# A change to a kernel

A Trainium2 kernel in raw Bass. Each change is traced through the code before it is run; then its result is given, and at the end why.

## The inputs

From the reference program:

~~~python
D_MODEL = 1024
BATCH = 1
SEQ = 1024
DEPTH = 2
DEC_BATCH = 8
DEC_SEQ = 4
PAST_LEN = 4096
PAGE_SIZE = 128
N_A_LAYERS = DEPTH // 2
N_B_LAYERS = DEPTH - N_A_LAYERS
D_CONV = D_MODEL
CONV_A_WIDTH = 31
HEAD_DIM = 64
N_HEADS = D_MODEL // HEAD_DIM
D_FF = ((8 * D_MODEL // 3 + 127) // 128) * 128
FFN_CONV_WIDTH = 3
Q_BLOCK = 128
SB_BIAS_INIT = -6.0
EPS = 1e-6
kernel_name = "yoco_conformer_stickbreaking_step"
_drawn_inputs = setup_inputs
def setup_inputs(seed: int = 0) -> dict:
    key = jax.random.key(seed)
    ks = iter(jax.random.split(key, 40))
    f32 = jnp.float32
    n_pages = PAST_LEN // PAGE_SIZE
    n_used = DEC_BATCH * n_pages
    n_pool = n_used + max(n_used // 4, 1)
    hd = N_HEADS * HEAD_DIM
    def nrm(shape, scale):
        return jax.random.normal(next(ks), shape, f32) * scale
    def gain(shape):
        return 1.0 + nrm(shape, 0.02)
    x_prompt = nrm((BATCH, SEQ, D_MODEL), 1.0)
    x_sample = nrm((DEC_BATCH, DEC_SEQ, D_MODEL), 1.0)
    state_conv_a = nrm((N_A_LAYERS, DEC_BATCH, CONV_A_WIDTH - 1, D_CONV), 0.5)
    state_ffn_conv = nrm((DEPTH, DEC_BATCH, FFN_CONV_WIDTH - 1, D_FF), 1.0)
    cache_k = nrm((n_pool, PAGE_SIZE, N_HEADS, HEAD_DIM), 1.0)
    cache_v = nrm((n_pool, PAGE_SIZE, N_HEADS, HEAD_DIM), 1.0)
    perm = jax.random.permutation(next(ks), n_pool)
    page_table = perm[:n_used].reshape(DEC_BATCH, n_pages).astype(jnp.int32)
    return {
        'x_prompt': x_prompt,
        'x_sample': x_sample,
        'state_conv_a': state_conv_a,
        'state_ffn_conv': state_ffn_conv,
        'cache_k': cache_k,
        'cache_v': cache_v,
        'page_table': page_table,
        'norm_mix_pre': gain((DEPTH, D_MODEL)),
        'norm_mix_post': gain((DEPTH, D_MODEL)),
        'norm_ffn_pre': gain((DEPTH, D_MODEL)),
        'norm_ffn_post': gain((DEPTH, D_MODEL)),
        'conv_w_glu': nrm((N_A_LAYERS, D_MODEL, 2 * D_CONV), D_MODEL ** -0.5),
        'conv_b_glu': nrm((N_A_LAYERS, 2 * D_CONV), 0.02),
        'conv_w_dw': nrm((N_A_LAYERS, CONV_A_WIDTH, D_CONV), CONV_A_WIDTH ** -0.5),
        'conv_b_dw': nrm((N_A_LAYERS, D_CONV), 0.02),
        'conv_ln_g': gain((N_A_LAYERS, D_CONV)),
        'conv_ln_b': nrm((N_A_LAYERS, D_CONV), 0.02),
        'conv_w_out': nrm((N_A_LAYERS, D_CONV, D_MODEL), D_CONV ** -0.5),
        'conv_b_out': nrm((N_A_LAYERS, D_MODEL), 0.02),
        'kv_norm': gain((D_MODEL,)),
        'w_k': nrm((D_MODEL, hd), D_MODEL ** -0.5),
        'w_v': nrm((D_MODEL, hd), D_MODEL ** -0.5),
        'w_q': nrm((N_B_LAYERS, D_MODEL, hd), D_MODEL ** -0.5),
        'w_o': nrm((N_B_LAYERS, hd, D_MODEL), hd ** -0.5),
        'sb_bias': SB_BIAS_INIT + nrm((N_B_LAYERS, N_HEADS), 0.1),
        'ffn_w_gate': nrm((DEPTH, D_MODEL, D_FF), D_MODEL ** -0.5),
        'ffn_w_up': nrm((DEPTH, D_MODEL, D_FF), D_MODEL ** -0.5),
        'ffn_w_dw': nrm((DEPTH, FFN_CONV_WIDTH, D_FF), FFN_CONV_WIDTH ** -0.5),
        'ffn_w_down': nrm((DEPTH, D_FF, D_MODEL), D_FF ** -0.5),
    }
def setup_inputs(seed=0):
    import zlib
    import numpy as np
    out = dict(_drawn_inputs(seed))
    spreads = {}
    factors = {'norm_ffn_post': 3.723, 'kv_norm': 2.83}
    for name, (base, spread) in spreads.items():
        noise = np.random.default_rng([zlib.crc32(name.encode()), seed]).standard_normal(out[name].shape)
        drawn = base * np.exp(spread * noise) if base else spread * noise
        out[name] = __import__('jax').numpy.asarray(drawn.astype(out[name].dtype))
    for name, factor in factors.items():
        out[name] = (out[name] * factor).astype(out[name].dtype)
    return out
~~~

## The kernel

This version passes the check below. Parts that the changes do not touch are left out, as marked.

~~~python
from contextlib import ExitStack
import concourse.bass as bass
from concourse import mybir
F32 = mybir.dt.float32
F32R = mybir.dt.float32r
I32 = mybir.dt.int32
ALU = mybir.AluOpType
ACT = mybir.ActivationFunctionType
ds = bass.ds
P = 128
D = 1024
KB = D // P
NP = 1024
DB, DQ = 8, 4
NS = DB * DQ
T = NP + NS
TT = NP // P
# ... lines 18 to 20 left out
ST = CW - 1
# ... lines 22 to 26 left out
NH = T // 2
HP1 = NP - NH
CH = [(0, 352), (352, 352), (704, 352)]
CW2 = NH // 2
(V_MIX_PRE, V_MIX_POST, V_FFN_PRE, V_FFN_POST, V_BGLU, V_BDW, V_LNG, V_LNB, V_BOUT, V_KV, V_DW) = (
    0, 2, 4, 6, 8, 10, 11, 12, 13, 14, 15)
NV = V_DW + CW
RING = 2
PE_TAPS = (10, 10, 10, 10, 10, 10, 10, 16)
EV = 16
# ... lines 37 to 39 left out
def yoco_step(nc, ins, outs):
# ... lines 41 to 47 left out
    ROW = 4 * T
    H_AT, AR_AT = base, base + KB * ROW
    WT_AT = AR_AT + 30 * ROW
    TB_AT = WT_AT + 6 * 4096
    SM_AT = TB_AT + 4 * ROW
    small = [SM_AT]
    def at(name, shape, dt, offset):
        return nc.alloc_sbuf_tensor_at(name, shape, dt, offset=offset)
# ... lines 56 to 62 left out
    hT = at("hT", [P, KB, T], F32, H_AT)
    xh = at("xh", [P, KB, T], F32R, AR_AT)
    xl = at("xl", [P, KB, T], F32R, AR_AT + 8 * ROW)
# ... lines 66 to 69 left out
    srow = at("srow", [120, 2, D], F32, AR_AT + 18 * ROW)
    WIN = ST + NP + 2
    UW = WIN + DB * (ST + DQ)
    UP = (UW + 7) // 8 * 8
    u = [at(f"u{j}", [P, UP], F32, O2 + j * 4 * UP) for j in range(2)]
    stA = at("stA", [P, KB, DB * ST], F32, O2 + 8 * UP)
# ... lines 76 to 80 left out
    def bench(name, n, shape=(P, NH)):
        return at(name, list(shape), F32, TB_AT + n * SL)
    xl32 = at("xl32", [P, KB, T], F32, AR_AT + 8 * ROW)
    frow0 = at("frow0", [19, FF], F32, AR_AT + 20 * ROW)
    junk = [at(f"junk{j}", [P, D], F32, TB_AT + 4096 * j) for j in range(2)]
# ... lines 86 to 104 left out
    tok = [at(f"tok{j}", [P, 5, P], F32, TB_AT + 2 * SL + j * 2560) for j in range(2)]
    aT = at("aT", [P, KB, T], F32, H_AT)
# ... lines 107 to 142 left out
    spot[0] = max(spot[0], AR_AT + 16 * ROW)
    kr = [stack(f"kr{j}", [P, D]) for j in range(KR)]
    vr = [stack(f"vr{j}", [P, D]) for j in range(VR - 2)] + late[1]
    kp, qp, vp = ([stack(f"{n}0", sh), late[0][i]] for i, (n, sh) in enumerate((("kp", [P, NP]), ("qp", [P, NP]), ("vp", [P, TT, P]))))
    assert spot[0] <= AR_AT + 30 * ROW, spot[0] - AR_AT - 30 * ROW
    rest = [at(f"rest{hh}", [P, 512], F32, TB_AT + 12416 + hh * 2048) for hh in range(2)]
    beta = [at(f"beta{hh}", [P, 512], F32, TB_AT + 4224 + hh * 2048) for hh in range(2)]
    wq = [at(f"wq{hh}", [P, 512], F32, TB_AT + 8320 + hh * 2048) for hh in range(2)]
    wt = [at(f"wt{hh}", [P, 512], F32, TB_AT + hh * 2048) for hh in range(2)]
# ... lines 152 to 154 left out
    later = at("later", [P, 512], F32, WT_AT + 6144)
    sq = [at(f"sq{k}", [P, T], F32, AR_AT + (8 + k) * ROW) for k in range(KB)]
    raw = [at(f"raw{j}", [P, KB, P], F32, WT_AT + j * 4096) for j in range(RING)]
    whi = [at(f"whi{j}", [P, KB, P], F32R, WT_AT + 8192 + j * 4096) for j in range(RING)]
    wlo = [at(f"wlo{j}", [P, KB, P], F32R, WT_AT + 16384 + j * 4096) for j in range(RING)]
    tmp = [at(f"tmp{j}", [P, T], F32, TB_AT + j * ROW) for j in range(2)]
    acc = at("acc", [P, T], F32, TB_AT + 2 * ROW)
    sig = at("sig", [P, T], F32, TB_AT)
    val = at("val", [P, T], F32, TB_AT + ROW)
    diag0 = at("diag0", [P, 10, P], F32, TB_AT + 2 * ROW)
    diag1 = at("diag1", [P, 6, P], F32, TB_AT + 2 * ROW + 5120)
    diag2 = at("diag2", [P, 8, P], F32, O2 + 8 * UP + 7680 + 1536 + 1088)
    spread = at("spread", [P, T], F32, TB_AT + 2 * ROW)
    rs = at("rs", [P, T], F32, TB_AT + 3 * ROW)
    GW = 2 + HP1 + DB * 6
    GP = (GW + 7) // 8 * 8
    gx = [at(f"gx{j}", [P, GP], F32, TB_AT + j * 4 * GP) for j in range(2)]
    CV = TB_AT + 8 * GP
    cv = [at(f"cv{j}", [P, NH], F32, CV + j * 4 * NH) for j in range(2)]
    gel = at("gel", [P, NH], F32, CV + 8 * NH)
    assert CV + 12 * NH <= TB_AT + 6 * SL
    ident = tiny("ident", [P, P])
    mean1 = tiny("mean1", [P, P])
    rs_x = at("rs_x", [P, NH], F32, small[0])
    om = tiny("om", [P, 256])
    oc = tiny("oc", [P, DB, HD])
    wz = at("wz", [P, KB, EV], F32, small[0] - 3072)
    ring_e = [acc1, rs_x]
# ... lines 183 to 187 left out
    vec = tiny("vec", [P, KB, NV])
# ... lines 189 to 194 left out
    with ExitStack() as ctx:
        PS = ctx.enter_context(nc.psum_tensor("PS", [P, 8, 512], F32))
        def sem(name):
            return ctx.enter_context(nc.semaphore(name))
# ... lines 199 to 201 left out
        x_sq, x_rt, x_rs, x_dg, x_sp, st_pe, st_a = (sem(f"load_{x}") for x in (
# ... lines 203 to 206 left out
        w_hi, w_lo, w_used = sem("weights_hi_made"), sem("weights_lo_made"), sem("weights_used")
        ps_a = sem("psum_read_act")
        n_sq, n_mean, n_rt, n_rs = (sem(f"norm_{x}") for x in ("squares", "mean", "root", "scale"))
# ... lines 210 to 212 left out
        n_t, n_hi, n_lo = sem("scaled"), sem("scaled_hi"), sem("scaled_lo")
        p_t, p_h = sem("post_scaled"), sem("residual_added")
        tr_pe, tr_v = sem("transposed"), sem("transposes_read_dve")
        g_sig, g_ev, g_u, g_win, g_dg, g_tap, g_cin, g_cv, g_tr, g_tre, g_dve, g_out, g_of, g_ut = (sem(f"glu_{x}") for x in (
            "sigmoid", "value_copied", "u", "window_states", "diagonals", "tap_sums", "tap_sums_copied", "conv", "state_transposed",
            "state_read", "vector_step", "state_stored", "state_buffer_free", "state_gathered"))
        g_z, g_wz, g_fa, g_sd = (sem(f"glu_{x}") for x in ("neighbours_added", "paired_taps", "first_taps", "samples_summed"))
        l_m, l_xc, l_t, l_dg, l_rs, l_z, l_sq = (sem(f"ln_{x}") for x in ("mean", "centred", "scaled", "diagonal", "scale_spread", "sums_cleared", "squares_paired"))
        f_cv, f_gel, f_p, f_hi, f_lo, f_v, f_st, f_ft = (sem(f"ffn_{x}") for x in (
            "conv", "gelu", "product", "product_hi", "product_lo", "vector_step", "rows_transposed", "rows_read"))
# ... lines 223 to 244 left out
        block = ctx.enter_context(nc.Block())
# ... lines 246 to 248 left out
        def ps(s, c, w):
            return PS[:, 3 * s + c, 0:w]
        first, uses, at_t, released, done_by = {}, {}, 0, [], {"act": 0, "dve": 0, "gate": 0}
        ffn_order = [f"{x}{{0}}{h}" for h in (0, 1) for x in ("up", "down")]
        for name in (["glu", "out00", "out01"] + [x.format(0) for x in ffn_order] + ["kv0", "kv1", "q0", "q1", "out10", "out11"]
# ... lines 254 to 257 left out
            for by in {"glu": [], "out": ["act"] * 8, "up": ["gate" if name[-1] == "0" else "act", "dve"] * FB, "down": ["act"] * 8, "kv": ["act"] * 16,
# ... lines 259 to 272 left out
        def load_tile(sp, t, b, src, nb):
            sp.wait_ge(w_lo, t + 1)
# ... lines 275 to 277 left out
        def split_hi(act, t, turn, b):
            act.wait_ge(w_raw[b], 16 * (turn + 1))
            act.wait_ge(w_used, t + 1)
            nc.scalar.copy(whi[b][:], raw[b][:]).then_inc(w_hi, 1)
        def split_lo(dve, t, b):
            dve.wait_ge(w_hi, t + 1)
            nc.vector.tensor_tensor(wlo[b][:], raw[b][:], whi[b][:].bitcast(F32), ALU.subtract).then_inc(w_lo, 1)
        def product(pe, t, b, s, nb, k0, hi, lo, chunks, start, stop, split=None):
            pe.wait_ge(w_lo, t + 3)
            for k in range(nb):
                if split is not None:
                    pe.wait_ge(n_lo, KB * split + k + 1)
                for wt, x in ((whi, hi), (whi, lo), (wlo, hi)):
                    for c, (c0, w) in enumerate(chunks):
                        mm = nc.tensor.matmul(ps(s, c, w), wt[b][:, k, :], x[:, k0 + k, c0:c0 + w],
                                              start=start and k == 0 and wt is whi and x is hi,
                                              stop=stop and k == nb - 1 and wt is wlo)
            mm.then_inc(w_used, 1)
        vec_rows = [(V_MIX_PRE, A["norm_mix_pre"], 2), (V_MIX_POST, A["norm_mix_post"], 2),
# ... lines 297 to 301 left out
        def load_sp(sp):
# ... lines 303 to 308 left out
            sp.wait_ge(x_sp, 2)
# ... lines 310 to 317 left out
        def load_pool(pool):
            for t, v in ((ident, 0.0), (mean1, 1.0 / D), (std, 1.0), (eps, EPS), (eps_k, EPS * 2.0 ** -20), (ssum, 1.0)):
# ... lines 320 to 325 left out
            nc.gpsimd.affine_select(out=ident[:], in_=ident[:], compare_op=ALU.not_equal, fill=1.0, base=0,
# ... lines 327 to 331 left out
        def load_pe(pe):
            def turned(t):
                n = P if t < TT else NS
                pe.wait_ge(ld_x[t], 16)
                if X_AFTER[t] is not None:
                    pe.wait_ge(tr_v, X_AFTER[t] + 1)
                for k in range(KB):
                    mm = nc.tensor.transpose(PS[:, X_BANK[t] + k // 4, (k % 4) * P:(k % 4) * P + n],
                                             xtok[0:n, t, k * P:(k + 1) * P], ident[0:n, 0:n])
                mm.then_inc(tr_pe, 1)
            def scales(part):
                pe.wait_ge(x_dg, part + 1)
                pe.wait_ge(tr_v, (1, EARLY)[part])
                if part == 0:
                    pe.wait_ge(g_wz, 1)
                for c in (2 * part, 2 * part + 1):
                    mm = nc.tensor.matmul(PS[:, 4 + c, 0:CW2], mean1[:], spread[:, CW2 * c:CW2 * c + CW2], start=True, stop=True)
                mm.then_inc(x_sp, 1)
# ... lines 350 to 353 left out
            for k in range(KB):
                mm = nc.tensor.transpose(PS[:, 4, k * NV:(k + 1) * NV], vrow[:, k * P:(k + 1) * P], ident[0:NV, 0:NV])
            mm.then_inc(st_pe, 1)
# ... lines 357 to 361 left out
        def load_act(act):
            for r, src, n in vec_rows:
                act.dma_start(vrow[r:r + n, :], src).then_inc(ld_v, 16)
            act.wait_ge(cst, 2)
            table("sqrt_and_others")
            for t in range(TT + 1):
                n = P if t < TT else NS
                act.wait_ge(ld_x[t], 16)
                if t >= 2:
                    act.wait_ge(x_sq, t - 1)
                nc.scalar.activation(junk[t % 2][0:n, :], xtok[0:n, t, :], ACT.Square, accum_out=ssum[0:n, t:t + 1]).then_inc(x_sq, 1)
                for a, b in ((0, EARLY), (EARLY, TT + 1)):
# ... lines 374 to 385 stand in the diff
                dve.wait_ge(tr_pe, t + 1)
                j = X_BANK[t]
                nc.vector.tensor_copy(hT[:, :, t * P:t * P + n],
                                      PS[:, j:j + 2, :].rearrange("p c (a n) -> p (c a) n", a=4)[:, :, 0:n]).then_inc(tr_v, 1)
            def inverse_roots(part, a, b):
                dve.wait_ge(x_rt, part + 1)
                nc.vector.reciprocal(std[:, a:b], std[:, a:b]).then_inc(x_rs, 1)
                dve.wait_ge(x_rs, part + 1)
                full_ = min(b, TT)
                ins_ = nc.vector.tensor_tensor(spread[:, a * P:full_ * P].rearrange("p (t n) -> p t n", n=P),
                                               bass.AP(ident, 0, [(P, P), (0, full_ - a), (1, P)]),
                                               bass.AP(std, a, [(10, P), (1, full_ - a), (0, P)]), ALU.mult)
                if b > TT:
                    ins_ = nc.vector.tensor_scalar(spread[:, NP:T], ident[:, 0:NS], std[:, TT:TT + 1], None, ALU.mult)
                ins_.then_inc(x_dg, 1)
            dve.wait_ge(cst, 2)
            for t in range(EARLY):
                turned(t)
            dve.wait_ge(st_pe, 1)
            nc.vector.tensor_copy(vec[:, :, :], PS[:, 4, 0:KB * NV].rearrange("p (k v) -> p k v", k=KB)).then_inc(g_wz, 1)
            inverse_roots(0, 0, EARLY)
            turned(EARLY)
            turned(EARLY + 1)
            dve.wait_ge(g_wz, 1)
            nc.vector.tensor_tensor(wz[:, :, 0:EV - 1], vec[:, :, V_DW:V_DW + 2 * EV - 2:2], vec[:, :, V_DW + 1:V_DW + 2 * EV - 2:2], ALU.add)
            nc.vector.tensor_copy(wz[:, :, EV - 1], vec[:, :, V_DW + CW - 1]).then_inc(g_wz, 1)
# ... lines 412 to 428 stand in the diff
            for m in range(1, KB):
                load_tile(sp, 2 * m, 0, cols(w_glu, KB + m), KB)
                load_tile(sp, 2 * m + 1, 1, cols(w_glu, m), KB)
        def glu_pe(pe):
# ... lines 433 to 439 stand in the diff
                if m >= 1:
                    pe.wait_ge(g_cin, m)
                for j in range(PE_TAPS[m]):
                    a = EV - PE_TAPS[m] + j
                    mm = nc.tensor.matmul(PS[:, 6, :], diag(m, j), pair_sums(m)[:, a:a + 512], start=j == 0, stop=j == PE_TAPS[m] - 1)
                mm.then_inc(g_tap, 1)
            def states(m):
                pe.wait_ge(g_ut, m + 1)
                if m >= 1:
                    pe.wait_ge(g_tre, m)
                else:
                    pe.wait_ge(f_ft, 1)
                nc.tensor.transpose(PS[0:ST, 7, 0:P], ut[:, 0:ST], ident[:, :])
                for j in range(2):
                    mm = nc.tensor.transpose(PS[0:120, 7, (j + 1) * P:(j + 2) * P],
                                             ut[:, ST + 120 * j:ST + 120 * j + 120], ident[:, :])
                mm.then_inc(g_tr, 1)
            def state_rows(r):
                pe.wait_ge(ld_s, 48)
                if r == 1:
                    pe.wait_ge(st_a, 1)
                for k in range(4 * r, 4 * r + 4):
                    for j in range(2):
# ... lines 463 to 472 stand in the diff
                if m == 0:
                    pe.wait_ge(st_a, 2)
                    ffn_rows_pe(pe, 0, frow0, 7)
                if m == KB - 1:
                    ln_pe_mean(pe, 0, KB - 2)
                taps(m)
                if m + 1 < KB:
                    gate_or_value(m + 1, 1)
                states(m)
        def table(name):
            nc.scalar.preload_act_table_set(name)
        def windows(m):
            return u[m % 2][:, WIN:UW].rearrange("p (b w) -> p b w", b=DB)
        def diag(m, j):
            if m % 2 == 0:
                return diag0[:, j, :]
            if j >= 14:
                return diag0[:, j - 14, :]
            return diag1[:, j, :] if j < 6 else diag2[:, j - 6, :]
        def second(m, n0, n1):
# ... lines 493 to 510 stand in the diff
                    act.wait_ge(g_u, m)
                for c, (c0, w) in enumerate(CH):
                    ins_ = nc.scalar.activation(sig[:, c0:c0 + w], ps(0, c, w), ACT.Sigmoid, bias=vec[:, m, V_BGLU + 1:V_BGLU + 2])
                ins_.then_inc(g_sig, 1)
            def value(m):
                act.wait_ge(w_used, 2 * m + 4)
                if m >= 1:
                    act.wait_ge(g_u, m)
                for c, (c0, w) in enumerate(CH):
                    ins_ = nc.scalar.activation(val[:, c0:c0 + w], ps(1, c, w), ACT.Identity, bias=vec[:, m, V_BGLU:V_BGLU + 1])
                ins_.then_inc(g_ev, 1)
            def tails(m):
# ... lines 523 to 526 left out
                nc.scalar.copy(ut[:, 0:ST], u[m % 2][:, NP:NP + ST])
                nc.scalar.copy(ut[:, ST:ST + DB * ST].rearrange("p (b s) -> p b s", b=DB),
                               windows(m)[:, :, DQ:DQ + ST]).then_inc(g_ut, 1)
            def first_taps(m):
                us = u[m % 2]
                if m < KB - 1:
                    act.wait_ge(g_sd, m + 1)
                    nc.scalar.activation(mT[:, m, NP:T], mT[:, m, NP:T], ACT.Identity, bias=vec[:, m, V_BDW:V_BDW + 1])
                else:
                    act.wait_ge(g_u, m + 1)
                    act.wait_ge(g_cv, m)
                    act.wait_ge(g_tap, m)
                nc.scalar.activation(second(m, 0, 513), us[:, 0:1025:2], ACT.Copy, scale=vec[:, m, V_DW:V_DW + 1]).then_inc(g_fa, 1)
                nc.scalar.activation(mT[:, m, 0:NP:2], us[:, 1:1024:2], ACT.Copy, scale=vec[:, m, V_DW + 1:V_DW + 2]).then_inc(g_fa, 1)
            def taps_out(m):
                act.wait_ge(g_tap, m + 1)
                if m == KB - 1:
                    act.wait_ge(g_cv, m)
                nc.scalar.activation(mT[:, m, 1:NP:2], PS[:, 6, :], ACT.Identity, bias=vec[:, m, V_BDW:V_BDW + 1]).then_inc(g_cin, 1)
            def states_out(m):
                act.wait_ge(g_tr, m + 1)
                if m >= 1:
# ... lines 549 to 572 stand in the diff
                if m + 1 < KB:
                    gate(m + 1)
                    split_hi(act, 2 * m + 4, m + 2, 0)
                if m == 0:
                    act.wait_ge(f_st, 1)
# ... lines 578 to 586 stand in the diff
                states_out(m)
                if m + 2 < KB:
                    states_in(m + 2)
        def glu_pool(pool):
            for m in range(KB):
                pool.wait_ge(g_tre, m + 1)
                pool.dma_start(oc_p[0, 0][:, m * P:(m + 1) * P], ustg[0:ST, 0, :]).then_inc(g_out, 16)
                for j in range(2):
                    pool.dma_start(oc_s[0].rearrange("b s d -> (b s) d")[120 * j:120 * j + 120, m * P:(m + 1) * P],
                                   ustg[:, j + 1, :]).then_inc(g_out, 16)
                pool.wait_ge(g_out, 48 * (m + 1))
                pool.sem_inc(g_of, 1)
        def glu_dve(dve):
            steps = [0]
            def then(ins_):
                steps[0] += 1
                ins_.then_inc(g_dve, 1)
            def own(n=0):
                dve.wait_ge(g_dve, steps[0] - n)
            def samples(m, prods):
                win = bass.AP(u[m % 2], WIN, [(UP, P), (ST + DQ, DB), (1, DQ), (1, CW)])
                wv = bass.AP(vec, m * NV + V_DW, [(KB * NV, P), (0, DB), (0, DQ), (1, CW)])
                dve.wait_ge(g_win, m + 1)
                dve.wait_ge(g_u, m + 1)
                then(nc.vector.tensor_tensor(prods.rearrange("p (b q w) -> p b q w", b=DB, q=DQ), win, wv, ALU.mult))
                own()
                smp = mT[:, m, NP:T]
# ... lines 614 to 616 left out
                else:
                    then(red)
                    own()
                    nc.vector.tensor_scalar(smp, smp, vec[:, m, V_BDW:V_BDW + 1], None, ALU.add).then_inc(g_sd, 1)
            split_lo(dve, 2, 0)
            for m in range(KB):
# ... lines 623 to 625 left out
                if m >= 2:
                    dve.wait_ge(g_tap, m - 1)
                    dve.wait_ge(g_ut, m - 1)
                nc.vector.tensor_tensor(us[:, ST:ST + NP], val[:, 0:NP], sig[:, 0:NP], ALU.mult)
                nc.vector.tensor_tensor(windows(m)[:, :, ST:ST + DQ], val[:, NP:T].rearrange("p (b q) -> p b q", b=DB),
                                        sig[:, NP:T].rearrange("p (b q) -> p b q", b=DB), ALU.mult).then_inc(g_u, 1)
                if m < KB - 1:
                    split_lo(dve, 2 * m + 3, 1)
# ... lines 634 to 637 left out
                if m == KB - 1:
                    dve.wait_ge(g_tap, m)
# ... lines 640 to 642 left out
                def tap_into(d, src, w):
                    then(nc.vector.scalar_tensor_tensor(out=d, in0=src, scalar=w, in1=d, op0=ALU.mult, op1=ALU.add))
                def weight(tap):
                    return vec[:, m, V_DW + tap:V_DW + tap + 1]
                n = EV - PE_TAPS[m]
                for a in range(EV):
                    paired = a - (EV - 1 - n)
# ... lines 650 to 657 left out
                    if 2 <= a < EV - 1:
                        own(1)
                    if 1 <= a < EV - 1:
                        tap_into(odd, us[:, 2 * a + 1:2 * a + 1024:2], weight(2 * a + 1))
                    if 0 <= paired < n:
# ... lines 663 to 667 left out
                        tap_into(both, pair_sums(m)[:, paired:paired + 512], wz[:, m, paired:paired + 1])
                    if a == 5 and 2 * m + 4 < first["out00"] + 2:
                        split_lo(dve, 2 * m + 4, 0)
# ... lines 671 to 676 left out
                nc.vector.scalar_tensor_tensor(out=odd, in0=odd, scalar=vec[:, m, V_BDW:V_BDW + 1], in1=even[:, 0:512],
                                               op0=ALU.add, op1=ALU.add).then_inc(g_cv, 1)
            samples(KB - 1, sig[:, 0:NS * CW])
        PARTS = ((0, P), (P, P), (2 * P, P), (3 * P, P), (4 * P, NH - 4 * P))
# ... lines 681 to 713 left out
        def ln_act_mean(act):
            act.wait_ge(l_m, 2)
            nc.scalar.copy(two(mean_h1[:]), PS[:, 2:4, 0:CW2]).then_inc(l_mc, 1)
        def ln_act_root(act, half, q):
# ... lines 718 to 720 left out
            nc.scalar.activation(std[0:w, 5 * half + 4:5 * half + 5], PS[0:w, bank, 4:5], ACT.Sqrt, bias=eps_k[0:w, 0:1],
                                 scale=2.0 ** -20).then_inc(n_rt, 1)
        def ln_dve_centre(dve, half, s0):
# ... lines 724 to 734 left out
            for k in range(KB):
                block = two(mT[:, k, cols_])
                mean = PS[:, 0:2, 0:CW2] if half == 0 else two(mean_h1[:])
                nc.vector.tensor_tensor(block, block, mean, ALU.subtract).then_inc(l_xc, 1)
# ... lines 739 to 743 left out
        def ln_dve_spread(dve, half, q):
# ... lines 745 to 752 left out
            nc.vector.tensor_scalar(spread[:, half * NH + 4 * P:half * NH + NH], ident[:, 0:w], std[:, 5 * half + 4:5 * half + 5], None,
                                    ALU.mult).then_inc(l_dg, 1)
        def ln_dve_scale(dve, half, k0, k1):
            dve.wait_ge(l_rs, 1 + half)
            cols_ = slice(half * NH, half * NH + NH)
            def low(k):
                dve.wait_ge(n_hi, KB * (1 + half) + k + 1)
                nc.vector.tensor_tensor(xl[:, k, cols_], xl32[:, k, cols_], xh[:, k, cols_].bitcast(F32),
                                        ALU.subtract).then_inc(n_lo, 1)
            for k in range(k0, k1):
                block = mT[:, k, cols_].rearrange("p (c w) -> p c w", c=2)
                nc.vector.tensor_tensor(block, block, PS[:, 4 + 2 * half:6 + 2 * half, 0:CW2], ALU.mult).then_inc(l_t, 1)
# ... lines 765 to 767 left out
        def ln_act(act, half, k0, k1):
            cols_ = slice(half * NH, half * NH + NH)
            for k in range(k0, k1):
                act.wait_ge(l_t, KB * half + k + 1)
                nc.scalar.activation(xl32[:, k, cols_], mT[:, k, cols_], ACT.Silu, bias=vec[:, k, V_LNB:V_LNB + 1],
                                     scale=vec[:, k, V_LNG:V_LNG + 1]).then_inc(n_t, 1)
                act.wait_ge(n_t, KB * (1 + half) + k + 1)
                nc.scalar.copy(xh[:, k, cols_], xl32[:, k, cols_]).then_inc(n_hi, 1)
        def set_free(pe, use):
            if use >= 3:
                by, done = released[use - 3]
                pe.wait_ge({"act": ps_a, "dve": f_p, "gate": f_g}[by], done)
# ... lines 780 to 785 left out
        def two(ap):
            return ap.rearrange("p (c w) -> p c w", c=2)
        def half_product(pe, t, use, hi, lo, nb=KB, k0=0, start=True, stop=True, made=None, split=CW2, kw=0, used=True):
            if start:
                set_free(pe, use)
            pe.wait_ge(w_lo, t + 3)
            s = 2 * (use % 3)
            for k in range(nb):
                if made is not None:
                    pe.wait_ge(n_lo, KB * made + k + 1)
# ... lines 796 to 800 left out
            if used:
                mm.then_inc(w_used, 1)
# ... lines 803 to 830 left out
        def root(act, kind, n, dst):
            c = CHAIN.index((kind, n))
            act.wait_ge(c_mean, c + 1)
            nc.scalar.activation(two(dst[:]), PS[:, 6:8, 0:CW2], ACT.Sqrt, bias=eps[:, 0:1]).then_inc(c_rt, 1)
# ... lines 835 to 849 left out
        def square_h(act, w, k, half, ring, post=None):
# ... lines 851 to 854 left out
            nc.scalar.activation(ring[k % 2][:], hT[:, k, half * NH:half * NH + NH], ACT.Square).then_inc(h_sq, 1)
# ... lines 856 to 861 left out
        def post(dve, p, k, src, gain, rs_, half):
            nc.vector.scalar_tensor_tensor(out=src, in0=src, scalar=vec[:, k, gain:gain + 1], in1=rs_[:],
                                           op0=ALU.mult, op1=ALU.mult).then_inc(p_t, 1)
# ... lines 865 to 867 left out
        def x_scaled(dve, k, half, gain, rs_, lo32):
            nc.vector.scalar_tensor_tensor(out=lo32[:, k, :], in0=hT[:, k, half * NH:half * NH + NH],
                                           scalar=vec[:, k, gain:gain + 1], in1=rs_[:],
                                           op0=ALU.mult, op1=ALU.mult).then_inc(n_t, 1)
        def x_high(act, a, k, hi, lo32):
            act.wait_ge(n_t, KB * a + k + 1)
            nc.scalar.copy(hi[:, k, :], lo32[:, k, :]).then_inc(n_hi, 1)
        def x_low(dve, a, k, hi, lo, lo32):
            dve.wait_ge(n_hi, KB * a + k + 1)
            nc.vector.tensor_tensor(lo[:, k, :], lo32[:, k, :], hi[:, k, :].bitcast(F32), ALU.subtract).then_inc(n_lo, 1)
        def x_plain_high(act, a, k, half, p, gain, hi):
            act.wait_ge(p_h, KB * p + k + 1)
            nc.scalar.activation(hi[:, k, :], hT[:, k, half * NH:half * NH + NH], ACT.Copy, scale=vec[:, k, gain:gain + 1]).then_inc(n_hi, 1)
        def x_plain_low(dve, a, k, half, gain, hi, lo):
            dve.wait_ge(n_hi, KB * a + k + 1)
            nc.vector.scalar_tensor_tensor(out=lo[:, k, :], in0=hT[:, k, half * NH:half * NH + NH], scalar=vec[:, k, gain:gain + 1],
                                           in1=hi[:, k, :].bitcast(F32), op0=ALU.mult, op1=ALU.subtract).then_inc(n_lo, 1)
# ... lines 885 to 895 left out
        def out_pe(pe, layer, half):
            c0 = half * NH
# ... lines 898 to 911 left out
        def out_evac(act, layer, half, n):
# ... lines 913 to 917 left out
            if layer == 0:
                ins_ = nc.scalar.activation(dst, out2(use), ACT.Identity, bias=bias)
            else:
                ins_ = nc.scalar.copy(dst, out2(use))
            ins_.then_inc(ps_a, 1)
        def out_act0(act, layer):
            if layer == 1:
                for k in range(KB):
                    nc.scalar.copy(xh[:, k, 0:NH], aT[:, k, 0:NH]).then_inc(n_hi, 1)
            for n in range(KB):
                if layer == 1 and n <= 1:
                    for k in range(4 * n, 4 * n + 4):
                        nc.scalar.copy(xh[:, k, NH:T], aT[:, k, NH:T]).then_inc(n_hi, 1)
                t = first[f"out{layer}0"] + n
                act.wait_ge(w_used, t + 3)
# ... lines 933 to 942 left out
        def out_dve0(dve, layer):
            def attention_low(half, k0, k1):
                for k in range(k0, k1):
                    c = slice(half * NH, half * NH + NH)
                    dve.wait_ge(n_hi, KB * (X_OUT[1] + half) + k + 1)
                    nc.vector.tensor_tensor(xl[:, k, c], aT[:, k, c], xh[:, k, c].bitcast(F32), ALU.subtract).then_inc(n_lo, 1)
# ... lines 949 to 961 left out
            if layer == 1:
                dve.sem_inc(n_t, 2 * KB)
        BLOCKS_IN = ((), (0,), (1, 2), (3, 4), (5,), (6, 7), (), ())
        LOWS_IN = ((), (), (), (), (0, 1), (), (2, 3, 4), (5, 6, 7))
        def out_act1(act, layer):
            p, w, a = 4 * layer, 4 * layer, X_FFN[layer]
            def block(k):
                square_h(act, w, k, 0, sqh, p)
                x_plain_high(act, a, k, 0, p, V_FFN_PRE + layer, xfh)
            table("sqrt_and_others")
            for n in range(KB):
                t = first[f"out{layer}1"] + n
                act.wait_ge(w_used, t + 3)
# ... lines 975 to 981 left out
        def out_dve1(dve, layer):
            p, w, a = 4 * layer, 4 * layer, X_FFN[layer]
            gain = V_MIX_POST + layer
            def block(k):
                post(dve, p, k, moA[:, k, :], gain, rs_m, 0)
            def low(k):
                x_plain_low(dve, a, k, 0, V_FFN_PRE + layer, xfh, xfl)
# ... lines 989 to 1005 left out
            dve.sem_inc(n_t, KB)
# ... lines 1007 to 1039 left out
        def up_act(act, layer, half):
# ... lines 1041 to 1046 left out
            for f in range(FB):
                F = FB * (2 * layer + half) + f
                t, use, g = t0 + 2 * f, u0 + 2 * f, gx[f % 2]
                act.wait_ge(w_used, t + 3)
# ... lines 1051 to 1075 left out
                nc.scalar.copy(p_hi(f), p_full(f)).then_inc(f_hi, 1)
        def up_dve(dve, layer, half):
            t0, u0 = first[f"up{layer}{half}"], uses[f"up{layer}{half}"]
            p = 4 * layer + 1 + half
            def then(ins_):
                conv_steps[0] += 1
                ins_.then_inc(f_v, 1)
            def own(n=0):
                dve.wait_ge(f_v, conv_steps[0] - n)
            def low(f):
                dve.wait_ge(f_hi, FB * (2 * layer + half) + f + 1)
                nc.vector.tensor_tensor(p_lo(f), p_full(f), p_hi(f).bitcast(F32), ALU.subtract).then_inc(f_lo, 1)
# ... lines 1088 to 1093 left out
            for f in range(FB):
# ... lines 1095 to 1105 left out
                if half == 0:
                    dve.wait_ge(w_used, t + 3)
# ... lines 1108 to 1154 left out
                dve.wait_ge(w_used, t + 4)
                nc.vector.tensor_tensor(two(p_full(f)), two(gel[:]), out2(u0 + 2 * f + 1), ALU.mult).then_inc(f_p, 1)
# ... lines 1157 to 1203 left out
        def down_act(act, layer, half):
# ... lines 1205 to 1209 left out
            for i in range(3 * KB):
# ... lines 1211 to 1213 left out
                act.wait_ge(w_used, t + 3)
                next_hi(act, t)
                if i % 3 == 2:
# ... lines 1217 to 1221 left out
                    if keep:
                        gain = vec[:, n, V_FFN_POST + 1:V_FFN_POST + 2]
                        nc.scalar.activation(two(dst), out2(u0 + n), ACT.Copy, scale=gain).then_inc(ps_a, 1)
                    else:
                        nc.scalar.copy(two(dst), out2(u0 + n)).then_inc(ps_a, 1)
# ... lines 1227 to 1271 left out
        def up_pool(pool, layer, half):
            if half == 1:
                pool.wait_ge(n_lo, KB * (X_FFN[layer] + 2))
# ... lines 1275 to 1338 left out
        def evac_turned(act, i, use, scale=1.0):
# ... lines 1340 to 1343 left out
            nc.scalar.activation(two(kbuf[i % 2][:]), out2(use), ACT.Copy, scale=scale).then_inc(ps_a, 1)
        def kv_act(act, half):
            if half == 0:
                parts_stored(act, 0, 1)
            for n in range(2 * KB):
# ... lines 1349 to 1353 left out
                act.wait_ge(w_used, t + 3)
# ... lines 1355 to 1391 left out
        def kv_pool(pool, half):
            for n in range(2 * KB):
                i = 16 * half + n
                if half == 0 and n == 0:
                    pool.wait_ge(w_used, first["kv0"] + 2)
# ... lines 1397 to 1400 left out
                if half == 1 and n == 0:
                    pool.wait_ge(w_used, first["kv1"] + 2)
# ... lines 1403 to 1409 left out
                if half == 1 and 1 <= n <= KB:
                    pool.dma_start(h_dram[:, n - 1, :], hT[:, n - 1, :]).then_inc(h_kept, 16)
# ... lines 1412 to 1437 left out
        def new_gates_act(act):
            act.wait_ge(s_bias, 1)
            act.wait_ge(s_n, 1)
            nc.scalar.activation(restn[:], PS[:, 6, 0:NS], ACT.Sigmoid, bias=nb[:], scale=-1.0).then_inc(s_na, 1)
            nc.scalar.activation(betan[:], PS[:, 6, 0:NS], ACT.Sigmoid, bias=pb[:]).then_inc(s_na, 1)
        def q_act(act, half):
            for n in range(KB):
                t, use = first[f"q{half}"] + n, uses[f"q{half}"] + n
                act.wait_ge(w_used, t + 3)
# ... lines 1447 to 1452 left out
        def q_dve(dve, half):
            step = [0]
            def then(ins_):
                step[0] += 1
                ins_.then_inc(s_nv, 1)
            def own():
                dve.wait_ge(s_nv, step[0])
            def small_cleared():
                dve.wait_ge(w_used, first["q1"] + 2)
                nc.vector.tensor_scalar(nsb[:], sbias[:], -1.0, None, ALU.mult).then_inc(a_nb, 1)
# ... lines 1463 to 1466 left out
            def queries_placed():
                own()
                dve.wait_ge(s_in, 48)
                for hh in range(2):
                    for e in range(2):
                        dst = bass.AP(qst, HD * hh * QSW + 32 * e + DQ * (2 * e + hh), [(QSW, HD), (256, DB), (64, 4), (1, DQ)])
                        src = bass.AP(qTs, HD * hh * PAIRS * NS + NS * e, [(PAIRS * NS, HD), (DQ, DB), (2 * NS, 4), (1, DQ)])
                        ins_ = nc.vector.tensor_copy(dst, src)
                        if hh == 1 and e == 1:
                            ins_.then_inc(s_q, 1)
                        else:
                            then(ins_)
            def rows_named():
# ... lines 1480 to 1491 left out
                nc.vector.tensor_scalar(nb[:], pb[:], -1.0, None, ALU.mult).then_inc(s_bias, 1)
            def new_weights():
# ... lines 1494 to 1500 left out
                nc.vector.tensor_tensor(bass.AP(wnb, 0, [(DB * NS, P), (NS + DQ, DB), (1, DQ)]),
                                        betan[:].rearrange("p (b j) -> p b j", b=DB),
                                        rn[:].rearrange("p (b j) -> p b j", b=DB)[:, :, 1:DQ + 1], ALU.mult).then_inc(s_nw, 1)
# ... lines 1504 to 1538 left out
        def q_done(eng):
            eng.wait_ge(w_used, first["out10"] + 2)
        def w_o_split(eng):
            eng.wait_ge(w_lo, first["out10"] + 4)
# ... lines 1543 to 1599 left out
        def smp_in_sp(sp):
            sp.wait_ge(w_used, first["q1"] + 2)
# ... lines 1602 to 1604 left out
            sp.dma_start(kTs[:], k_dram[:, :, NP:T].rearrange("a p t -> p a t")).then_inc(s_in, 16)
            sp.dma_start(qTs[:], q_dram[:, :, NP:T].rearrange("a p t -> p a t")).then_inc(s_in, 16)
# ... lines 1607 to 1633 left out
        def mix_begin_sp(sp):
            sp.wait_ge(w_used, first["q0"] + 2)
# ... lines 1636 to 1796 left out
        def mix_act(act):
            def page_copied(x):
# ... lines 1799 to 1802 left out
                nc.scalar.copy(kt[:, 0:4, m * P:(m + 1) * P], PS[:, turn_bank("page", x, 0), :].rearrange("p (a s) -> p a s", a=4)).then_inc(s_ka, 1)
            def page_rests(c):
# ... lines 1805 to 1807 left out
                nc.scalar.activation(rests[:], PS[:, 2, :], ACT.Sigmoid, bias=nb[:], scale=-1.0).then_inc(s_g, 1)
# ... lines 1809 to 1812 left out
            def page_weights_placed(c):
# ... lines 1814 to 1816 left out
                nc.scalar.copy(wT[c % 2][:], PS[:, turn_bank("pages", c), :].rearrange("p (m r) -> p m r", m=CP)).then_inc(t_read, 1)
            def prompt_rests(u):
# ... lines 1819 to 1822 left out
                for hh in range(2):
# ... lines 1824 to 1826 left out
                    nc.scalar.activation(rest[hh][:, 0:w], PS[:, 4 + hh, 0:w], ACT.Sigmoid,
                                         bias=nsb[:, h:h + 1], scale=-1.0).then_inc(a_sg, 1)
# ... lines 1829 to 1837 left out
            def prompt_weights_placed(u, hh):
# ... lines 1839 to 1844 left out
                nc.scalar.copy(wt[hh][:, 0:w], PS[:, turn_bank("prompt", u, hh), 0:w]).then_inc(t_read, 1)
# ... lines 1846 to 1867 left out
        def mix_dve(dve):
# ... lines 1869 to 1874 left out
            def page_remainders(c):
# ... lines 1876 to 1883 left out
                nc.vector.tensor_tensor_scan(backwards(rems, RSW, at0, 512), backwards(rests, 512, 0, 512),
                                             bass.AP(zero, 0, [(1, P), (0, 512)]), rems[:, at0 + 512:at0 + 513], ALU.mult, ALU.max).then_inc(s_r, 1)
            def page_weights(c):
# ... lines 1887 to 1891 left out
                nc.vector.tensor_tensor(ws[:], betas[:], rems[:, at0 + 1:at0 + 513], ALU.mult).then_inc(s_w, 1)
            def own_heads(b):
# ... lines 1894 to 1896 left out
                nc.vector.tensor_tensor(om[:].rearrange("p (h d) -> p h d", d=HD), PS[:, 3, 0:256].rearrange("p (h d) -> p h d", d=HD),
                                        bass.AP(ownh, 0, [(4, P), (1, 4), (0, HD)]), ALU.mult).then_inc(s_o, 1)
# ... lines 1899 to 1903 left out
            def prompt_remainders(u):
                pr, i, kc = ATT[u]
                w, c0 = keys_of(i, kc), r_col(i, kc)
                for hh in range(2):
# ... lines 1908 to 1913 left out
                    nc.vector.tensor_tensor_scan(backwards(rem[hh], RW, c0, w), backwards(rest[hh], 512, 0, w),
                                                 floor, rem[hh][:, c0 + w:c0 + w + 1], ALU.mult, ALU.max).then_inc(a_r, 1)
            def prompt_weights(u, hh):
                pr, i, kc = ATT[u]
                w, c0 = keys_of(i, kc), r_col(i, kc)
# ... lines 1919 to 1924 left out
                nc.vector.tensor_tensor(wq[hh][:, 0:w], beta[hh][:, 0:w], rem[hh][:, c0 + 1:c0 + 1 + w],
                                        ALU.mult).then_inc(a_w, 1)
# ... lines 1927 to 1976 left out
        def y_early_act(act, t):
# ... lines 1978 to 1982 left out
            nc.scalar.copy(dst[0:w, 0:512], PS[0:w, 6, :]).then_inc(y_a, 1)
# ... lines 1984 to 2000 left out
        def ffn_turned(j, k0, k1):
            c0, w = PARTS[j]
# ... lines 2003 to 2028 left out
        def end_dve(dve):
# ... lines 2030 to 2034 left out
            for j, (dst, _, w) in enumerate(Y_ROWS[4:8] + Y_ROWS[9:10]):
# ... lines 2036 to 2038 left out
                nc.vector.scalar_tensor_tensor(out=rows, in0=PS[0:w, b:b + 2, :], scalar=std[0:w, j:j + 1], in1=rows,
                                               op0=ALU.mult, op1=ALU.add).then_inc(y_f, 1)
# ... lines 2041 to 2089 left out
        def _(pe):
            pe.sem_inc(w_used, 2)
# ... lines 2092 to 2142 left out
        def _(dve):
            dve.sem_inc(w_lo, 2)
# ... lines 2145 to 2167 left out
        def _(pool):
# ... lines 2169 to 2176 left out
            pool.wait_ge(w_used, first["q1"] + 2)
# ... lines 2178 to 2184 left out
            pool.wait_ge(n_lo, KB * (X_OUT[1] + 2))
            pool.dma_start(hT[:], h_dram).then_inc(h_back, 16)
# ... lines 2187 to 2210 left out
~~~

## The check

Each version is built for the chip and then run in the instruction-level simulator with its race detector on. The run must end, and the outputs must be finite and agree with the reference within bounds. A version can fail by a data race, a semaphore race, a deadlock, NaN or inf, wrong values, a read of memory that it has not written, or a refusal by the build. The simulator fills memory that was never written with NaN and refuses most reads of bytes that still belong to an earlier tile.

## Change 1, to the kernel above

~~~diff
--- before.py
+++ after.py
@@ -374,12 +374,25 @@
                     if t == b - 1:
                         act.wait_ge(x_sq, b)
                         nc.scalar.activation(std[:, a:b], ssum[:, a:b], ACT.Sqrt, bias=eps_k[:, 0:1], scale=2.0 ** -30).then_inc(x_rt, 1)
+            def scales_out(part):
+                act.wait_ge(x_sp, part + 1)
+                c = slice(part * NH, part * NH + NH)
+                nc.scalar.copy(two(rs[:, c]), PS[:, 4 + 2 * part:6 + 2 * part, 0:CW2]).then_inc(x_rt, 1)
+            scales_out(0)
             table("sigmoid_and_others")
-            for b in range(2):
-                split_hi(act, b, 0, b)
+            split_hi(act, 0, 0, 0)
+            scales_out(1)
+            act.wait_ge(g_wz, 2)
             for k in range(KB):
                 act.wait_ge(n_t, k + 1)
                 nc.scalar.copy(xh[:, k, :], xl32[:, k, :]).then_inc(n_hi, 1)
+                if k == 0:
+                    split_hi(act, 1, 0, 1)
+                if 2 <= k <= 6:
+                    diagonals(act, 0, 2 * k - 4, 2 * k - 2)
+                if k == 5:
+                    state_rows_out(act, 0)
+            state_rows_out(act, 1)
         def load_dve(dve):
             def turned(t):
                 n = P if t < TT else NS
@@ -412,17 +425,19 @@
             for t in range(EARLY + 2, TT + 1):
                 turned(t)
             inverse_roots(1, EARLY, TT + 1)
-            dve.wait_ge(x_sp, 2)
-            four = lambda ap: ap.rearrange("p (c w) -> p c w", c=4)
+            dve.wait_ge(x_rt, 4)
             def low(k):
                 dve.wait_ge(n_hi, k + 1)
                 nc.vector.tensor_tensor(xl[:, k, :], xl32[:, k, :], xh[:, k, :].bitcast(F32), ALU.subtract).then_inc(n_lo, 1)
             for k in range(KB):
-                nc.vector.scalar_tensor_tensor(out=four(xl32[:, k, :]), in0=four(hT[:, k, :]), scalar=vec[:, k, V_MIX_PRE:V_MIX_PRE + 1],
-                                               in1=PS[:, 4:8, 0:CW2], op0=ALU.mult, op1=ALU.mult).then_inc(n_t, 1)
-                if k < 2:
-                    split_lo(dve, k, k)
-                if k >= 1:
+                nc.vector.scalar_tensor_tensor(out=xl32[:, k, :], in0=hT[:, k, :], scalar=vec[:, k, V_MIX_PRE:V_MIX_PRE + 1],
+                                               in1=rs[:], op0=ALU.mult, op1=ALU.mult).then_inc(n_t, 1)
+                if k == 0:
+                    split_lo(dve, 0, 0)
+                    low(0)
+                if k == 1:
+                    split_lo(dve, 1, 1)
+                if k >= 2:
                     low(k - 1)
             low(KB - 1)
         def glu_sp(sp):
@@ -433,7 +448,7 @@
             def gate_or_value(m, b):
                 if m >= 1:
                     pe.wait_ge((g_sig, g_ev)[b], m)
-                product(pe, 2 * m + b, b, b, KB, 0, xh, xl, CH, True, True, 0)
+                product(pe, 2 * m + b, b, b, KB, 0, xh, xl, CH, True, True)
             def taps(m):
                 pe.wait_ge(g_z, m + 1)
                 pe.wait_ge(g_dg, m + 1 if m < KB - 1 else KB + 1)
@@ -463,10 +478,27 @@
                         c0 = (k % 2) * 240 + j * 120
                         mm = nc.tensor.transpose(PS[:, 6 + k % 4 // 2, c0:c0 + 120], srow[:, j, k * P:(k + 1) * P], ident[0:120, 0:120])
                 mm.then_inc(st_pe, 1)
-            gate_or_value(0, 0)
-            state_rows(0)
-            gate_or_value(0, 1)
-            state_rows(1)
+            def first_pair():
+                def block(b, k):
+                    if k == 0:
+                        pe.wait_ge(w_lo, b + 3)
+                    if b == 0:
+                        pe.wait_ge(n_lo, k + 1)
+                    for wt, x in ((whi, xh), (whi, xl), (wlo, xh)):
+                        for c, (c0, w) in enumerate(CH):
+                            mm = nc.tensor.matmul(ps(b, c, w), wt[b][:, k, :], x[:, k, c0:c0 + w],
+                                                  start=k == 0 and wt is whi and x is xh, stop=k == KB - 1 and wt is wlo)
+                    if k == KB - 1:
+                        mm.then_inc(w_used, 1)
+                for k in range(KB + 2):
+                    if k < KB:
+                        block(0, k)
+                    if k >= 2:
+                        block(1, k - 2)
+                    if k in (4, 6):
+                        state_rows(k // 2 - 2)
+            pe.wait_ge(x_rt, 4)
+            first_pair()
             for m in range(KB):
                 if m + 1 < KB:
                     gate_or_value(m + 1, 0)
@@ -493,18 +525,25 @@
             return mT[:, KB - 1, n0:n1] if m < KB - 1 else u[(m + 1) % 2][:, n0:n1]
         def pair_sums(m):
             return second(m, 520, 520 + 527)
+        def diagonals(act, m, j0, j1):
+            if m >= 2:
+                act.wait_ge(g_tap, m - 1 if j0 == 0 else m)
+            for j in range(j0, j1):
+                a = EV - PE_TAPS[m] + j
+                ins_ = nc.scalar.activation(diag(m, j), ident[:], ACT.Copy, scale=wz[:, m, a:a + 1])
+            if j1 == min(14, PE_TAPS[m]) or j0 == 14:
+                ins_.then_inc(g_dg, 1)
+        def state_rows_out(act, r):
+            act.wait_ge(st_pe, r + 2)
+            for j in range(2):
+                k = 4 * r + 2 * j
+                ins_ = nc.scalar.copy(stA[:, k:k + 2, :], PS[:, 6 + j, 0:480].rearrange("p (k v) -> p k v", k=2))
+            ins_.then_inc(st_a, 1)
         def glu_act(act):
             def states_in(m):
                 if m >= 2:
                     act.wait_ge(g_cv, m - 1)
                 nc.scalar.copy(windows(m)[:, :, 0:ST], stA[:, m, :].rearrange("p (b s) -> p b s", b=DB)).then_inc(g_win, 1)
-            def diagonals(m, j0=0, j1=14):
-                if m >= 2:
-                    act.wait_ge(g_tap, m - 1 if j0 == 0 else m)
-                for j in range(j0, min(j1, PE_TAPS[m])):
-                    a = EV - PE_TAPS[m] + j
-                    ins_ = nc.scalar.activation(diag(m, j), ident[:], ACT.Copy, scale=wz[:, m, a:a + 1])
-                ins_.then_inc(g_dg, 1)
             def gate(m):
                 act.wait_ge(w_used, 2 * m + 3)
                 if m >= 1:
@@ -549,24 +588,14 @@
                     act.wait_ge(g_of, m)
                 nc.scalar.copy(ustg[0:ST, 0, :], PS[0:ST, 7, 0:P])
                 nc.scalar.copy(ustg[:, 1:3, :], PS[0:120, 7, P:3 * P].rearrange("p (j n) -> p j n", j=2)).then_inc(g_tre, 1)
-            def state_rows_out(r):
-                act.wait_ge(st_pe, r + 2)
-                for j in range(2):
-                    k = 4 * r + 2 * j
-                    ins_ = nc.scalar.copy(stA[:, k:k + 2, :], PS[:, 6 + j, 0:480].rearrange("p (k v) -> p k v", k=2))
-                ins_.then_inc(st_a, 1)
-            act.wait_ge(g_wz, 2)
-            for m in range(2):
-                diagonals(m)
-            gate(0)
-            split_hi(act, 2, 1, 0)
-            state_rows_out(0)
-            value(0)
-            split_hi(act, 3, 1, 1)
-            state_rows_out(1)
             act.wait_ge(st_a, 2)
             for m in range(2):
                 states_in(m)
+            split_hi(act, 2, 1, 0)
+            gate(0)
+            value(0)
+            split_hi(act, 3, 1, 1)
+            diagonals(act, 1, 0, 10)
             for m in range(KB):
                 tails(m)
                 first_taps(m)
@@ -578,9 +607,9 @@
                     nc.scalar.copy(fT[:, :, :], PS[:, 7, 0:19 * FB].rearrange("p (f r) -> p f r", f=FB)).then_inc(f_ft, 1)
                 taps_out(m)
                 if m + 2 < KB:
-                    diagonals(m + 2)
+                    diagonals(act, m + 2, 0, min(14, PE_TAPS[m + 2]))
                 if m == KB - 2:
-                    diagonals(KB - 1, 14, 16)
+                    diagonals(act, KB - 1, 14, 16)
                 if m + 1 < KB:
                     value(m + 1)
                     split_hi(act, 2 * m + 5, m + 2, 1)
~~~

### Trace

1. Hunks in order.
- `load_act`: adds `scales_out` (reads PSUM banks 4-5 and 6-7, writes `rs`, increments `x_rt`). It splits weight tile 0 early and tile 1 at k = 0, waits `g_wz` 2, and writes layer-block 0's diagonals (`diag0`, `g_dg`) and `stA` (`st_a`) inside or after the k loop.
- `load_dve`: waits `x_rt` 4 instead of `x_sp` 2. `scalar_tensor_tensor` now reads `rs` instead of PSUM banks 4-7, and `split_lo`/`low` are reordered.
- `gate_or_value`: drops the `split` argument, so its product no longer waits on `n_lo`.
- `glu_pe`: `first_pair` interleaves tiles 0 and 1 over banks 0-5, with `state_rows` at k = 4 and 6.
- `diagonals` and `state_rows_out` move to outer scope, and `g_dg` increments only at the end of a group.
- `glu_act` prologue: the moved work goes out, and the order becomes `states_in`, `split_hi`, `gate(0)`, `value(0)`, `split_hi`, `diagonals(act, 1, 0, 10)`.
- Call sites of `diagonals` gain explicit bounds.

2. `x_rt` count. The two `Sqrt` activations bring it to 1 and 2, then `scales_out(0)` and `scales_out(1)` to 3 and 4, all on ScalarE. `inverse_roots(part)` waits `part + 1`, so it needs 1 and 2. Both square roots are issued before `scales_out(0)`, which waits `x_sp` 1; PE's `scales(0)` waits `x_dg` 1, from `inverse_roots(0)`. For part 1, `x_dg` 2 needs `x_rt` 2, already issued. No cycle, and no increment can stand in for another, because ScalarE alone makes them.

3. PSUM in `scales_out`. Part 0 reads `PS[:, 4:6, 0:CW2]` and part 1 reads `PS[:, 6:8, 0:CW2]`, after `x_sp` 1 and 2. With NH = 528 and CW2 = 264, `two(rs[:, c])` has shape [P, 2, 264], which agrees. PE's next writes to banks 0-7 follow `pe.wait_ge(x_rt, 4)`. That wait also stands after `x_sp` 2, hence after `x_dg` 2, which follows the `turned` copies in DVE order. Banks are safe here.

4. DVE's read of `rs`. Does each column have a writer? Part 0 writes columns 0-527 and part 1 writes 528-1055. `dve.wait_ge(x_rt, 4)` covers both. The new operands are all fp32 SBUF with shape [P, 1056], which is legal for VectorE.

5. Weight split counts. `split_hi(act, 0, 0, 0)` waits `w_used` 1, and PE begins with `sem_inc(w_used, 2)`. Tile 1's `split_hi` waits 2, also met. DVE's `split_lo(0)` at k = 0 waits `w_hi` 1, and `split_lo(1)` at k = 1 waits `w_hi` 2, which ScalarE raises after its k = 0 copy. That copy needs only `n_t` 1. No cycle.

6. `first_pair` progress. Block (0, 4) needs `n_lo` 5, which is `low(4)`, issued by DVE at k = 5 and needing `n_hi` 5. `state_rows(0)` then raises `st_pe` to 2. ScalarE at k = 5 waits for `st_pe` 2 after raising `n_hi` to 6, so PE has what it needs. Block (0, 6) needs `n_lo` 7, hence `n_hi` 7 at ScalarE's k = 6, which follows `state_rows_out(0)`. `state_rows(1)` waits `st_a` 1, already raised. The final `state_rows_out(1)` waits `st_pe` 3. This drains. Block (1, k-2) has its `n_lo` covered by block (0, k), since it runs behind it.

7. Accumulation groups. Tile 0 uses banks 0-2 and tile 1 banks 3-5, with `start` on k = 0 of each chunk's first matmul. The Trainium skill's PSUM page makes the clearing region one bank by written quadrants, so two open groups in distinct banks do not disturb each other. State transposes use banks 6 and 7. Closed.

8. `g_dg` counts. Block 0 calls end with j1 = 10 = `min(14, 10)`, one increment. Block 1 gives the second. For KB-1, j1 = 14 gives one and j0 = 14 another, nine in total = KB + 1. PE's waits agree.

9. Where do the early diagonals land? `diag0` starts at `TB_AT + 2 * ROW` and holds ten blocks of 128 x 4 = 512 bytes, so it occupies bytes 0 to 5119 from there. ROW = 4 x 1056 = 4224. `spread` occupies bytes 0-4223 from the same start. `rs`, at `TB_AT + 3 * ROW`, occupies 4224-8447. Blocks 0-7 (0-4095) lie in `spread`; block 8 is 4096-4607 and block 9 is 4608-5119. Blocks 8 and 9 therefore overwrite bytes 0-895 of `rs`, its columns 0-223.

10. Is `spread` free for blocks 0-7? Its readers are the PE matmuls of `scales`, whose `x_sp` reaches 2 before `scales_out(1)`. ScalarE issues the diagonals after that wait. Closed.

11. Is `rs` free for blocks 8 and 9? ScalarE's loop does `act.wait_ge(n_t, k + 1)` and then `diagonals(act, 0, 2 * k - 4, 2 * k - 2)`. First trip with diagonals, k = 2: blocks 0-1. Middle, k = 4: blocks 4-5. Last, k = 6: blocks 8-9, after `n_t` 7. That wait proves DVE's scaling of k = 0 to 6 complete. DVE's scaling of k = 7 still reads `in1=rs[:]`, all 1056 columns, and raises `n_t` to 8.

12. Could another edge order the two? DVE at k = 6 scales block 6, runs `low(5)` (needing `n_hi` 6), then at k = 7 scales block 7 before `low(6)`. Scaling 7 therefore waits for at most `n_hi` 6, from ScalarE before its k = 6 trip. In the other direction ScalarE waits for `n_t` 7, not 8. `state_rows_out(0)` at k = 5 depends on PE through `n_lo` 5, not on DVE's k = 7. In `diagonals`, the `g_tap` wait exists only for m >= 2. Nothing orders ScalarE's write of `diag0[:, 8:10, :]` with DVE's read of `rs[:, 0:224]`. The overlap page says independent engines synchronize only through semaphores: the Trainium skill's architecture page calls unsynced concurrent access to the same memory a real hazard. The race holds on any schedule as a missing edge.

13. Correction of the page reference in step 12: the statement is in the architecture overview alone. Remaining places: `wz` is awaited through `act.wait_ge(g_wz, 2)` before the diagonals. `gate_or_value` without `split` is called only for m >= 1, after `first_pair` has waited `n_lo` 8. `stA` is now written during the load phase; what else lies at `O2 + 8 * UP` is in left-out lines, so nothing rests on it.

14. Weighing. Semaphore counts, progress, banks and operands close. One fault stands: ScalarE's diagonal blocks 8 and 9 overwrite the start of `rs` after `n_t` 7 while VectorE's eighth scaling reads it with no edge between them. It could also give wrong values for k = 7, but the race detector meets the unordered pair first. The forecast is a data race on the bytes shared by `diag0` and `rs`.

Verdict before the run: it fails with a data race (chance of passing: 4 in 100).

### Result

The version failed with a data race.

~~~text
RaceCondition: Single-core race (core 0)
WRITE(diag0_183) without proper synchronization with prior op READ(rs_187) which is DVE instruction #33, but this WRITE is only synchronized with DVE instructions through #31.
Prior Instruction I-41753 : DVE TensorScalarPtr out=[dt.float32@xl32_61_set+7392:[[8448, 128], [1, 1056]]] in=[dt.float32@hT_49_set+7392:[[8448, 128], [1, 1056]], dt.float32@vec_205_set+322:[[368, 128], [1, 1]], dt.float32@rs_187_set:[[1056, 128], [1, 1056]]] op0=AluOpType.mult reverse0=False op1=AluOpType.mult reverse1=False apply_transpose=False is_tensor_scalar_addr=False is_scalar_tensor_tensor=True is_tensor_tensor_scan=False negate_second_output=False  update:S[scaled]++1
Current Instruction I-36073 : ACT Activation out=[dt.float32@diag0_183_set+1024:[[1280, 128], [1, 128]]] in=[dt.float32@ident_193_set:[[128, 128], [1, 128]], 0, dt.float32@wz_198_set+14:[[128, 128], [1, 1]], 0] func=ActivationFunctionType.Copy 
~~~

## Trying a fix

Steps 9 to 12 found this fault: `diag0_183_set+1024` is block 8, written by ScalarE after `n_t` 7; DVE #33 is the scaling at `xl32` +7392, k = 7, reading `rs`. Blocks 8 and 9 need `n_t` 8, which the k = 7 trip already awaits.

~~~diff
--- before.py
+++ after.py
@@ -389,6 +389,6 @@
                 if k == 0:
                     split_hi(act, 1, 0, 1)
-                if 2 <= k <= 6:
-                    diagonals(act, 0, 2 * k - 4, 2 * k - 2)
+                if k >= 3:
+                    diagonals(act, 0, 2 * k - 6, 2 * k - 4)
                 if k == 5:
                     state_rows_out(act, 0)
~~~

Trips 3 to 7 write blocks 0 to 9 in pairs, so blocks 8 and 9 follow `n_t` 8, the last read of `rs`. The call with j1 = 10 still raises `g_dg` once. VectorE's eighth scaling needs at most `n_hi` 6, so no cycle arises. The remaining risk is a second overlap through left-out addresses, such as those of `stA` or `u`, now written earlier; a pass is likely. Chance of passing: 84 in 100.

The patched version passed the check.

The pass confirms that with blocks 8 and 9 moved behind `n_t` 8 the check finds no race; the patched version was not run on a chip. The patch cures the fault. It gives up one thing: the diagonals start one trip later, and the last pair no longer overlaps the eighth scaling. An `act.wait_ge(n_t, KB)` ahead of blocks 8 and 9 in the k = 6 trip would order the same pair.

## Why change 1 failed

The rule is in the Trainium skill's architecture page: engines run in parallel, ordered only by semaphores, and unsynced access to the same memory is a real hazard. Before the change the load phase's scaling read PSUM, not `rs`, and block 0's diagonals followed the whole loop, hence `n_t` 8. A chip could read wrong scales; not run.

The trace in hindsight. Steps 9, 11 and 12 decided it, and they hold. Step 12 wrote "The overlap page"; step 13 names the architecture overview as the source. Step 3 relied on bank use by `turned`, whose `X_BANK` values are not printed, and step 13 left open what lies at `stA`. The patched version keeps both and passed, so the check found no fault in either.

To carry over. When a change moves a write, or moves an operand into another buffer, work out the byte ranges of the buffers that may overlap. Then check that the write is ordered after every earlier use of the shared bytes. If a loop reads them on every trip, that includes the read of its last trip.
